# A change to a kernel

A Trainium2 kernel in raw Bass. Each change is traced through the code before it is run; then its result is given, and at the end why.

## The inputs

From the reference program:

~~~python
D_MODEL = 1024
BATCH = 1
SEQ = 256
DEPTH = 2
DEC_BATCH = 8
DEC_SEQ = 1
PAST_LEN = 1024
PAGE_SIZE = 128
N_POOL_LAYERS = (DEPTH + 1) // 2
N_NSA_LAYERS = DEPTH // 2
POOL_WINDOWS = (2, 4, 8, 16)
N_POOL_GROUPS = len(POOL_WINDOWS)
POOL_GROUP = D_MODEL // N_POOL_GROUPS
POOL_BUF = max(POOL_WINDOWS) - 1
N_HEADS = 16
HEAD_DIM = D_MODEL // N_HEADS
N_KV_HEADS = 4
GQA = N_HEADS // N_KV_HEADS
CMP_BLOCK = 32
SLC_BLOCK = 64
SLC_TOPK = 16
WINDOW = 512
Q_BLOCK = 64
N_BRANCH = 3
KV_W = N_KV_HEADS * HEAD_DIM
Q_W = N_HEADS * HEAD_DIM
NSA_IN_COLS = Q_W + 6 * KV_W + N_BRANCH * N_HEADS
FORCE_BONUS = 1000.0
D_FF = 3584
N_EXPERTS = 8
TOP_K = 2
EPS = 1e-6
NEG = -1e30
kernel_name = 'pool_nsa_hybrid_decode_step'
_drawn_inputs = setup_inputs
def setup_inputs(seed: int = 0) -> dict:
    key = jax.random.key(seed)
    k = jax.random.split(key, 24)
    f32 = jnp.float32
    n_pages = PAST_LEN // PAGE_SIZE
    n_used = DEC_BATCH * n_pages
    n_phys = n_used + n_used // 4
    win_buf = min(WINDOW, PAST_LEN)
    def nrm(kk, shape, s):
        return jax.random.normal(kk, shape, f32) * s
    page_table = jax.random.permutation(k[5], n_phys)[:n_used].astype(jnp.int32).reshape(DEC_BATCH, n_pages)
    return {
        'x_prompt': nrm(k[0], (BATCH, SEQ, D_MODEL), 1.0),
        'x_sample': nrm(k[1], (DEC_BATCH, DEC_SEQ, D_MODEL), 1.0),
        'state_pool': nrm(k[2], (N_POOL_LAYERS, DEC_BATCH, POOL_BUF, D_MODEL), 1.0),
        'cache_kv': nrm(k[3], (N_NSA_LAYERS, n_phys, PAGE_SIZE, 4, N_KV_HEADS, HEAD_DIM), 1.0),
        'state_win': nrm(k[4], (N_NSA_LAYERS, DEC_BATCH, win_buf, 2, N_KV_HEADS, HEAD_DIM), 1.0),
        'page_table': page_table,
        'norm_mix': 1.0 + nrm(k[6], (DEPTH, D_MODEL), 0.05),
        'w_pool': nrm(k[7], (N_POOL_LAYERS, N_POOL_GROUPS, POOL_GROUP, POOL_GROUP), POOL_GROUP ** -0.5),
        'pool_scale': 0.5 + nrm(k[8], (N_POOL_LAYERS, D_MODEL), 0.05),
        'w_nsa_in': nrm(k[9], (N_NSA_LAYERS, D_MODEL, NSA_IN_COLS), D_MODEL ** -0.5),
        'w_cmp_k': (1.0 + nrm(k[10], (N_NSA_LAYERS, CMP_BLOCK, N_KV_HEADS), 0.1)) / CMP_BLOCK,
        'w_cmp_v': (1.0 + nrm(k[11], (N_NSA_LAYERS, CMP_BLOCK, N_KV_HEADS), 0.1)) / CMP_BLOCK,
        'w_nsa_out': nrm(k[12], (N_NSA_LAYERS, Q_W, D_MODEL), Q_W ** -0.5),
        'norm_ffn': 1.0 + nrm(k[13], (DEPTH, D_MODEL), 0.05),
        'w_ffn_gate': nrm(k[14], (N_POOL_LAYERS, D_MODEL, D_FF), D_MODEL ** -0.5),
        'w_ffn_up': nrm(k[15], (N_POOL_LAYERS, D_MODEL, D_FF), D_MODEL ** -0.5),
        'w_ffn_down': nrm(k[16], (N_POOL_LAYERS, D_FF, D_MODEL), D_FF ** -0.5),
        'w_router': nrm(k[17], (N_NSA_LAYERS, D_MODEL, N_EXPERTS), D_MODEL ** -0.5),
        'w_moe_gate': nrm(k[18], (N_NSA_LAYERS, N_EXPERTS, D_MODEL, D_FF), D_MODEL ** -0.5),
        'w_moe_up': nrm(k[19], (N_NSA_LAYERS, N_EXPERTS, D_MODEL, D_FF), D_MODEL ** -0.5),
        'w_moe_down': nrm(k[20], (N_NSA_LAYERS, N_EXPERTS, D_FF, D_MODEL), D_FF ** -0.5),
        'norm_final': 1.0 + nrm(k[21], (D_MODEL,), 0.05),
    }
def setup_inputs(seed=0):
    import zlib
    import numpy as np
    out = dict(_drawn_inputs(seed))
    spreads = {}
    factors = {'w_cmp_k': 8.0, 'w_cmp_v': 6.163}
    for name, (base, spread) in spreads.items():
        noise = np.random.default_rng([zlib.crc32(name.encode()), seed]).standard_normal(out[name].shape)
        drawn = base * np.exp(spread * noise) if base else spread * noise
        out[name] = __import__('jax').numpy.asarray(drawn.astype(out[name].dtype))
    for name, factor in factors.items():
        out[name] = (out[name] * factor).astype(out[name].dtype)
    return out
~~~

## The kernel

This version passes the check below. Parts that the changes do not touch are left out, as marked.

~~~python
from contextlib import ExitStack
import numpy as np
import concourse.bass as bass
from concourse import mybir
F32 = mybir.dt.float32
I32 = mybir.dt.int32
ALU = mybir.AluOpType
ACT = mybir.ActivationFunctionType
AX = mybir.AxisListType.X
P = 128
D = 1024
NC = D // P
TP = 256
TS = 8
T = TP + TS
EPS = 1e-6
NEG = -1e30
POOL_WINDOWS = (2, 4, 8, 16)
POOL_BUF = 15
NH, NKV, GQA, HD = 16, 4, 4, 64
KVW = NKV * HD
QW = NH * HD
PAST = 1024
PAGE = 128
NPAGE = PAST // PAGE
CMP = 32
NCMP_P = TP // CMP
NCMP_D = PAST // CMP
SLC = 64
NSLC_D = PAST // SLC
WIN = 512
FORCE = 1000.0
SCALE = HD ** -0.5
DFF = 3584
NE = 8
FG = 512
NG = DFF // FG
FS = FG // P
NSLOT = 7
TILE = NC * FG
CAP = T // 3
NTC = 3
MAXI = NE + 8
EXPERT_TILES = 3 * NG
USES_BEFORE = 4
SLOPES = np.exp2(-8.0 * np.arange(1, NH + 1, dtype=np.float32) / NH).astype(np.float32)
# ... lines 47 to 64 left out
    kp, g, k2 = np.arange(2)[:, None, None], np.arange(4)[None, :, None], np.arange(2)[None, None, :]
# ... lines 66 to 85 left out
def const_columns():
    at, cols = 0, {}
    for name, a in constants().items():
        cols[name] = (at, a.shape[1])
        at += a.shape[1]
    return cols, at
class Steps:
    def __init__(self, eng, sem):
        self.eng, self.sem, self.n, self.per, self.it = eng, sem, 0, 0, None
    def __call__(self, ins):
        ins.then_inc(self.sem, 1)
        self.n += 1
    def settle(self):
        if self.it is None:
            self.eng.wait_ge(self.sem, self.n)
        else:
            self.eng.wait_ge(self.sem, self.it * self.per + self.n)
    def loop(self, it, per):
        self.it, self.per, self.start = it, per, self.n
    def end(self):
        assert self.n - self.start == self.per, (self.n - self.start, self.per)
        self.it = None
def bc(ap, axis, n):
    shape = list(ap.shape)
    shape.insert(axis, n)
    return ap.unsqueeze(axis).to_broadcast(shape)
def build(nc, x_prompt, x_sample, state_pool, cache_kv, state_win, page_table, norm_mix, w_pool, pool_scale,
# ... lines 113 to 117 left out
    with ctx:
        def sb(name, shape, dt=F32):
            return ctx.enter_context(nc.sbuf_tensor(name, shape, dt))
        def sem(name):
            return ctx.enter_context(nc.semaphore(name))
        mm = nc.tensor.matmul
        tr = nc.tensor.transpose
        Q_SLOT0 = (EXPERT_TILES + 3) % NSLOT
        cols, n_const = const_columns()
        cst = sb("cst", [P, n_const])
        def K(name, rows=P):
            a, n = cols[name]
            return cst[0:rows, a:a + n]
        ident = K("ident")
        ones = K("ones")
        ring = sb("ring", [P, NSLOT, TILE])
        xT = sb("xT", [P, NC, T])
        hT = sb("hT", [P, NC, T])
# ... lines 136 to 146 left out
        wb = sb("wb", [P, 2, NKV, 4])
        AR = 15800
        arena = sb("arena", [P, AR])
        banks = ctx.enter_context(nc.psum_tensor("banks", [P, 8, 512], F32))
        def carve(base, *sizes):
            out, at = [], 0
            for n in sizes:
                out.append(base[:, at:at + n])
                at += n
            assert at <= base.shape[1], (at, base.shape)
            return out
# ... lines 158 to 179 left out
        KC_, VC_, KS_, VS_, KW_, VW_ = range(6)
# ... lines 181 to 188 left out
        gd = gd_f.rearrange("p (r h) -> p r h", r=3)
        pn = pn_f.rearrange("p (r b) -> p r b", r=2)
        late = ring[:, 0:3, :].rearrange("p s n -> p (s n)")
        kb0, kb1, kb2, kt_f, kw_f, vcT_f, kcT_f = carve(late, 3072, 3072, 3072, 1024, 1024, 512, 128)
        kbuf = [kb0, kb1, kb2]
        KT = kt_f.rearrange("p (s t) -> p s t", s=2)
        KWn = kw_f.rearrange("p (c n) -> p c n", c=4)
        vcT = vcT_f.rearrange("p (b a n) -> p b a n", b=TS, a=2)
        kcT = kcT_f.rearrange("p (s a n) -> p s a n", s=2, a=2)
        PR_f, PT_f, pst_f = carve(ring[:, (Q_SLOT0 + 1) % NSLOT, :], 4 * 512, 3 * 512, 4 * 8)
        PR = PR_f.rearrange("p (s r t) -> p s r t", s=4, r=2)
        PT = PT_f.rearrange("p (s t) -> p s t", s=3)
        pst = pst_f.rearrange("p (s n r) -> p s n r", s=4, n=4)
        NEG_MAX, SUM, INV_SUM, WEIGHT = range(4)
        vcn = late[:, 9216:9216 + 2048].rearrange("p (b n) -> p b n", b=TS)
        PsT_f, PwT_f, PcT, PnT_f = carve(qz_f, 1024, 512, 128, 256)
        PsT = PsT_f.rearrange("p (c m) -> p c m", c=8)
        PwT = PwT_f.rearrange("p (c m) -> p c m", c=4)
        PnT = PnT_f.rearrange("p (r m) -> p r m", r=2)
        (_, xn_f, xe_f, mh_f, msg, ysb_f, ynat, Pm_f, Gm_f, GT, lg_f, l2_f, eq_f, oh1_f, oh2_f, sel_f, gate_f,
         posx_f, gx_f, one, ovr, items_f, yout_f) = carve(
# ... lines 210 to 242 left out
        kt_ps, kt_act, kt_dve, sc_done, comp_ps, kc_sb, kc_used = (sem(n) for n in (
            "kt_ps", "kt_act", "kt_dve", "sc_done", "comp_ps", "kc_sb", "kc_used"))
        dec_read, dec_max, dec_exp, imp_in, imp_ps, gd_ps, dprob = (sem(n) for n in (
            "dec_read", "dec_max", "dec_exp", "imp_in", "imp_ps", "gd_ps", "dprob"))
        ps_ps, ps_in, ps_max, ps_exp, pw_ready, pt_ps, pt_sb, pv_done, o_sb = (sem(n) for n in (
            "ps_ps", "ps_in", "ps_max", "ps_exp", "pw_ready", "pt_ps", "pt_sb", "pv_done", "o_sb"))
        vcn_ps, vcn_sb, pdt_ps, pdt_sb, od_ps, od_sb, wo_ps, wo_added = (sem(n) for n in (
            "vcn_ps", "vcn_sb", "pdt_ps", "pdt_sb", "od_ps", "od_sb", "wo_ps", "wo_added"))
        xn_ps, xn_act, xn_dve, lg_ps, top_gap, top_exp, sel_ready, pos_ps, table_ready = (sem(n) for n in (
            "xn_ps", "xn_act", "xn_dve", "lg_ps", "top_gap", "top_exp", "sel_ready", "pos_ps", "table_ready"))
        P_ready, G_ready, xe_ps, xe_sb, mgu_ps, msilu, mhid, mdn_ps = (sem(n) for n in (
            "P_ready", "G_ready", "xe_ps", "xe_sb", "mgu_ps", "msilu", "mhid", "mdn_ps"))
        ysb_done, gt_ps, gt_sb, yn_ps, yn_sb, so_ps, so_added, yt_ps, yt_sb = (sem(n) for n in (
            "ysb_done", "gt_ps", "gt_sb", "yn_ps", "yn_sb", "so_ps", "so_added", "yt_ps", "yt_sb"))
        dve_steps, eps_ready, wq_ready = sem("dve_steps"), sem("eps_ready"), sem("wq_ready")
        KV_TILE0 = EXPERT_TILES
        Q_TILE0 = KV_TILE0 + 3
        O_TILE0 = Q_TILE0 + 2
        assert O_TILE0 + 2 == USES_BEFORE * NSLOT
        N_PROJ = 21
        UNITS = 6 * TS
        def slot_view(s, shape):
            if shape == "up":
                return ring[:, s, :].rearrange("p (c f) -> p c f", c=NC)
            return ring[:, s, :].rearrange("p (q n) -> p q n", q=FS)
        def extra(s):
            return 16 if s in (O_TILE0 % NSLOT, (O_TILE0 + 1) % NSLOT) else 0
        def wait_tile(eng, t):
            eng.wait_ge(tile_in[t % NSLOT], 16 * (t // NSLOT + 1) + (16 if t >= O_TILE0 else 0))
        def wait_expert_tile(eng, i, j):
            s, u = j % NSLOT, j // NSLOT
            eng.wait_ge(tile_in[s], i * (16 * 3) + (16 * (USES_BEFORE + u + 1) + extra(s)))
        def ffn_tile(wg, wu, wd, j):
            g, kind = divmod(j, 3)
            if kind < 2:
                w = (wg, wu)[kind]
                return w.rearrange("(c p) f -> p c f", p=P)[:, :, g * FG:(g + 1) * FG], "up"
            return wd.rearrange("(q p) n -> p q n", p=P)[:, g * FS:(g + 1) * FS, :], "down"
        def kb_value(n):
            return sum(16 * (4 if m < 2 * TS else 9) for m in range(n % 3, n + 1, 3))
        GCOL = QW + 6 * KVW
# ... lines 284 to 286 left out
        def _(sp):
# ... lines 288 to 295 left out
            for t in range(EXPERT_TILES + 5):
# ... lines 297 to 311 left out
                else:
                    c0 = (t - Q_TILE0) * FG
                    src, shape = w_in_v[:, :, c0:c0 + FG], "up"
                sp.dma_start(slot_view(s, shape), src).then_inc(tile_in[s], 16)
                if t == 4:
                    sp.dma_start(router[:, :, :], w_router[0].rearrange("(c p) e -> p c e", p=P)).then_inc(router_in, 16)
# ... lines 318 to 322 left out
            for n in range(2):
                t = O_TILE0 + n
                g, kind = divmod(t - NSLOT, 3)
                sp.wait_ge(down_ps if kind == 2 else gu_ps, (NC if kind == 2 else FS) * (g + 1))
                for k2 in range(2):
                    r0 = (2 * n + k2) * GQA * HD
                    sp.dma_start(slot_view(t % NSLOT, "down")[HD * k2:HD * (k2 + 1)],
                                 w_nsa_out[0, r0:r0 + GQA * HD].rearrange("(g d) n -> d g n", d=HD)
                                 ).then_inc(tile_in[t % NSLOT], 16)
            sp.wait_ge(proj_ps, 12)
            sp.wait_ge(pages_in, 16)
            def load_pages(b, half, dst, c0, c1, done):
                for n in range(4):
                    at = b * NPAGE + half * 4 + n
                    pid = sp.value_load(pages[0:1, at:at + 1], min_val=0, max_val=cache_kv.shape[1] - 1)
                    src = cache_kv[0, bass.ds(pid, 1)].rearrange("o t s k d -> (o t) (s k d)")
                    sp.dma_start(dst[:, n], src[:, c0:c1]).then_inc(done, 16)
            def expert_tile(i, j, weights):
                s = j % NSLOT
                if j >= NSLOT or not isinstance(i, int):
                    g, kind = divmod(j - NSLOT if j >= NSLOT else j + 2 * NSLOT, 3)
                    back = 0 if j >= NSLOT else NG
                    sp.wait_ge(mgu_ps if kind < 2 else mdn_ps, i * NG + (g + 1 - back))
                src, shape = ffn_tile(*weights, j)
                sp.dma_start(slot_view(s, shape), src).then_inc(tile_in[s], 16)
            first = [w[0, 0] for w in (w_moe_gate, w_moe_up, w_moe_down)]
            for b in range(TS):
                for half in range(2):
                    n = 2 * b + half
                    if n >= 3:
                        sp.wait_ge(comp_ps, n - 2)
                    load_pages(b, half, kbuf[n % 3].rearrange("p (n c) -> p n c", n=4), 0, 3 * KVW, kb_in[n % 3])
                if b:
# ... lines 356 to 360 left out
            for b in range(TS):
                n = 2 * TS + b
                if b < 3:
                    sp.wait_ge(comp_ps, n - 2)
                else:
                    sp.wait_ge(od_ps, b - 2)
                for half in range(2):
                    load_pages(b, half, kbuf[n % 3][:, half * 1024:(half + 1) * 1024].rearrange("p (n c) -> p n c", n=4),
                               3 * KVW, 4 * KVW, kb_in[n % 3])
                sp.dma_start(kbuf[n % 3][:, 2048:3072].rearrange("p (c n) -> p c n", c=4),
                             state_win[0, b, :, 1].rearrange("(c p) k d -> p c (k d)", p=P)).then_inc(kb_in[n % 3], 16)
            sp.wait_ge(od_ps, TS)
            for j in range(3):
                expert_tile(0, j, first)
            sp.wait_ge(pv_done, 32)
            expert_tile(0, 4, first)
            sp.wait_ge(wo_ps, NC)
            for j in range(5, EXPERT_TILES):
                expert_tile(0, j, first)
            def dyn(w, e):
                return w[0, bass.ds(e, 1)].rearrange("o a b -> (o a) b")
            with sp.Fori(1, NE) as i:
                for j in range(EXPERT_TILES):
                    expert_tile(i, j, [dyn(w, i) for w in (w_moe_gate, w_moe_up, w_moe_down)])
# ... lines 385 to 425 left out
        def _(pe):
            def norm_sums(k):
                for half in range(2):
                    pe.wait_ge(sq_ready, 2 * k + half + 1)
                    for c in range(4 * half, 4 * half + 4):
                        last = mm(banks[:, 7, 0:T], ones, sq[:, c], start=(c == 0), stop=(c == NC - 1))
                last.then_inc(ms_ready, 1)
            def h_chunk(k, c):
                pe.wait_ge(h_ready, NC * k + c + 1)
            def keep_clock(n, bank):
                for _ in range(n):
                    mm(banks[:, bank, :], ones, cst[:, 0:512], start=True, stop=True)
# ... lines 438 to 440 left out
            for c in range(NC):
                for j in range(2):
                    tr(banks[:, c, j * P:(j + 1) * P], x_nat[:, j, c * P:(c + 1) * P], ident)
                tr(banks[:, c, TP:T], xs_nat[0:TS, c * P:(c + 1) * P], ident[0:TS, 0:TS]).then_inc(xt_ps, 1)
            pe.wait_ge(vecs_in, 6 * 16)
            pe.wait_ge(xt_dve, 3)
            tr(banks[:, 2, 0:48], vec_rows[:, :], ident[0:48, 0:48]).then_inc(vec_ps, 1)
            pe.wait_ge(xt_act, 4)
            norm_sums(0)
# ... lines 450 to 566 left out
            for h in range(NH):
                k, g = divmod(h, GQA)
                a, k2 = divmod(k, 2)
                half = slice(HD * k2, HD * (k2 + 1))
                for i in range(2):
                    at = 256 + (i * NH + h) * NCMP_P
                    last = mm(banks[:, 7 - k2, at:at + NCMP_P], qT[half, a, g, i * P:(i + 1) * P], kcp[half, a, :],
                              start=True, stop=True)
            last.then_inc(cs_ps, 1)
            pe.wait_ge(proj_act, 10)
            mm(banks[:, 2, 0:KVW], K("blk_of", NCMP_P), vcn_p[0:NCMP_P, :], start=True, stop=True).then_inc(rep_ps, 1)
            keep_clock(5, 0)
            pe.wait_ge(qz_ready, 1)
            pe.wait_ge(wb_ready, 1)
            pe.wait_ge(nat_act, 5)
            pe.wait_ge(cs_in, 1)
            pe.wait_ge(gate_e, 1)
            for r, kind in enumerate((KS_, KW_)):
                for b in range(TS):
                    for a in range(2):
                        mm(banks[:, 3, r:r + 1], qz[:, a, b], zkv[:, 2 * kind + a, TP + b:TP + b + 1],
                           start=(r == 0 and b == 0 and a == 0), stop=(b == TS - 1 and a == 1), skip_group_check=True)
            def key_unit(n):
                b, u = divmod(n, 6)
                if u < 4:
                    hf, a = divmod(u, 2)
                    m = 2 * b + hf
                    if a == 0:
                        pe.wait_ge(kb_in[m % 3], 64 * (m // 3 + 1))
                    src = kbuf[m % 3].rearrange("p (n c) -> p n c", n=4)[:, :, 2 * KVW + P * a:2 * KVW + P * (a + 1)]
                else:
                    a = u - 4
                    if a == 0:
                        pe.wait_ge(kw_in, 16 * (b + 1))
                    src = KWn[:, :, P * a:P * (a + 1)]
                if n >= 2:
                    pe.wait_ge(kt_dve if n % 2 else kt_act, (n - 2) // 2 + 1)
                for c in range(4):
                    last = tr(banks[:, 4 + n % 2, c * P:(c + 1) * P], src[:, c, :], ident)
                last.then_inc(kt_ps, 1)
            def unit_scores(n):
                b, u = divmod(n, 6)
                a, bank = (u % 2, u // 2) if u < 4 else (u - 4, 2)
                pe.wait_ge(kt_dve if n % 2 else kt_act, n // 2 + 1)
                if n == 4:
                    pe.wait_ge(vcz_ready, 2)
                mm(banks[:, bank, :], qz[:, a, b], KT[:, n % 2], start=(b == 0 and a == 0),
                   stop=(b == TS - 1 and a == 1), skip_group_check=True).then_inc(sc_done, 1)
            def compress_half(m):
                b, hf = divmod(m, 2)
                if hf == 0 and b >= 2:
                    pe.wait_ge(kc_sb, b - 1)
                v = kbuf[m % 3].rearrange("p (n c) -> p n c", n=4)
                for s in range(2):
                    for pg in range(4):
                        for a in range(2):
                            at = ((s * NPAGE + 4 * hf + pg) * 2 + a) * 8
                            last = mm(banks[:, 6 + b % 2, at:at + 8], v[:, pg, s * KVW + P * a:s * KVW + P * (a + 1)],
                                      wb[:, s, 2 * a:2 * a + 2, :], start=True, stop=True)
                last.then_inc(comp_ps, 1)
            def compressed_scores(b):
                pe.wait_ge(kc_sb, b + 1)
                for a in range(2):
                    last = mm(banks[:, 3, 32:32 + NCMP_D], qz[:, a, b], kcT[:, b % 2, a],
                              start=False, stop=(b == TS - 1 and a == 1), skip_group_check=True)
                last.then_inc(kc_used, 1)
            for n in range(UNITS):
                key_unit(n)
                if n:
                    unit_scores(n - 1)
                if n % 6 in (1, 3):
                    compress_half(2 * (n // 6) + (n % 6) // 2)
                if n % 6 == 0 and n:
                    compressed_scores(n // 6 - 1)
            unit_scores(UNITS - 1)
            compressed_scores(TS - 1)
            pe.wait_ge(cs_w, 1)
            pe.wait_ge(kc_sb, TS)
            for i in range(2):
                last = tr(banks[:, 7, P * i:P * (i + 1)], pcp_f[:, P * i:P * (i + 1)], ident)
            last.then_inc(pcT_ps, 1)
            pe.wait_ge(gates_ready, 1)
            mm(banks[:, 6, 64:112], K("spread_b", TS), gn[0:TS, 2, :], start=True, stop=True).then_inc(gd_ps, 1)
            pe.wait_ge(dec_read, 1)
            for b in range(TS):
# ... lines 652 to 656 left out
            pe.wait_ge(imp_in, 1)
            mm(banks[:, 6, 0:NSLC_D], K("same_kv"), sm16[:, 0:NSLC_D], start=True, stop=True).then_inc(imp_ps, 1)
            def where(n):
                m, r = divmod(n, 4)
                a, g = divmod(m, GQA)
                k2, i = divmod(r, 2)
                return m, a, g, k2, i, slice(HD * k2, HD * (k2 + 1))
            def prompt_scores(n):
                m, a, g, k2, i, half = where(n)
                if n >= 2:
                    pe.wait_ge(ps_in, n - 1)
                for r, kind in enumerate((KS_, KW_)):
                    last = mm(banks[:, 4 + n % 2, 256 * r:256 * r + P * (i + 1)], qT[half, a, g, i * P:(i + 1) * P],
                              zkv[half, 2 * kind + a, 0:P * (i + 1)], start=True, stop=True)
                last.then_inc(ps_ps, 1)
            def prompt_transposes(n):
                i = n % 2
                pe.wait_ge(pw_ready, n + 1)
                if n >= 2:
                    pe.wait_ge(pt_sb, n - 1)
                for r in range(2):
                    for t in range(i + 1):
                        at = (r * (i + 1) + t) * P
                        last = tr(banks[:, 2 + n % 2, at:at + P], PR[:, n % 4, r, t * P:(t + 1) * P], ident)
                last.then_inc(pt_ps, 1)
            def prompt_values(n):
                m, a, g, k2, i, half = where(n)
                if n % 4 == 0:
                    if m >= 2:
                        pe.wait_ge(o_sb, m - 1)
                    mm(banks[:, m % 2, 0:TP], vcz[:, m], pcT, start=True, stop=False, skip_group_check=True)
                pe.wait_ge(pt_sb, n + 1)
                for r, kind in enumerate((VS_, VW_)):
                    for t in range(i + 1):
                        at = (r * (i + 1) + t) * P
                        c0 = kind * KVW + (2 * a + k2) * HD
                        last = mm(banks[half, m % 2, i * P:(i + 1) * P], kvn[:, t, c0:c0 + HD],
                                  PT[:, n % 3, at:at + P], start=False, stop=(r == 1 and t == i),
                                  skip_group_check=True)
                last.then_inc(pv_done, 1)
            def decode_values(b, quarter):
                n = 2 * TS + b
                if quarter == 0:
                    pe.wait_ge(kb_in[n % 3], kb_value(n))
                hs = slice(NH * b, NH * (b + 1))
                for a in range(2):
                    out = banks[:, 6, P * a + NH * b:P * a + NH * (b + 1)]
                    if quarter == 0:
                        mm(out, vcn[0:NCMP_D, b, P * a:P * (a + 1)], PcT[0:NCMP_D, hs], start=False, stop=False,
                           skip_group_check=True)
                    for c in range(3 * quarter, 3 * quarter + 3):
                        src = kbuf[n % 3][:, c * KVW + P * a:c * KVW + P * (a + 1)]
                        prob = PsT[:, c, hs] if c < 8 else PwT[:, c - 8, hs]
                        last = mm(out, src, prob, start=False, stop=(c == 11), skip_group_check=True)
                if quarter == 3:
                    last.then_inc(od_ps, 1)
            pe.wait_ge(pcT_sb, 1)
            for n in range(35):
                if n < 32:
                    prompt_scores(n)
                if n == 1:
                    pe.wait_ge(vcn_sb, 4)
                    pe.wait_ge(dprob, 1)
                    for c in range(8):
                        last = tr(banks[:, c // 4, (c % 4) * P:(c % 4 + 1) * P], sc_s[:, c * P:(c + 1) * P], ident)
                        if c % 4 == 3:
                            last.then_inc(pdt_ps, 1)
                    for c in range(4):
                        last = tr(banks[:, 2, c * P:(c + 1) * P], sc_w[:, c * P:(c + 1) * P], ident)
                    last.then_inc(pdt_ps, 1)
                    tr(banks[0:NCMP_D, 3, 0:P], sc_c, ident)
                    for r in range(2):
                        last = tr(banks[0:TS, 3, P * (r + 1):P * (r + 2)], pn[:, r, :], ident)
                    last.then_inc(pdt_ps, 1)
                    pe.wait_ge(pdt_sb, 5)
                    for r, kind in enumerate((VS_, VW_)):
                        for a in range(2):
                            mm(banks[:, 6, P * a:P * (a + 1)], kvs[0:TS, kind * KVW + P * a:kind * KVW + P * (a + 1)],
                               PnT[0:TS, r, :], start=(r == 0 and a == 0), stop=False, skip_group_check=True)
                if 2 <= n < 34:
                    prompt_transposes(n - 2)
                if n >= 3:
                    prompt_values(n - 3)
                if 2 <= n < 34:
                    decode_values((n - 2) // 4, (n - 2) % 4)
            for c in range(2):
                wait_tile(pe, O_TILE0 + c)
            pe.wait_ge(od_sb, 1)
            for c in range(NC):
                if c >= 4:
                    pe.wait_ge(wo_added, c - 3)
                for m in range(8):
                    a, g = divmod(m, GQA)
                    last = mm(banks[:, 4 + c % 4, 0:T],
                              slot_view((O_TILE0 + a) % NSLOT, "down")[:, g, c * P:(c + 1) * P], hT[:, m],
                              start=(m == 0), stop=(m == 7))
                last.then_inc(wo_ps, 1)
# ... lines 754 to 779 left out
            def gather():
                for c in range(NC):
                    for j in range(NTC):
                        last = mm(banks[:, 6 + c // 4, (c % 4) * CAP:(c % 4 + 1) * CAP],
                                  xn[0:CAP, j, c * P:(c + 1) * P], Pm[0:CAP, j, :], start=(j == 0), stop=(j == NTC - 1))
                last.then_inc(xe_ps, 1)
# ... lines 786 to 792 left out
            def expert_up(i, g):
# ... lines 794 to 799 left out
                for kind in range(2):
                    wait_expert_tile(pe, i, 3 * g + kind)
                    w = slot_view((3 * g + kind) % NSLOT, "up")
                    for s in range(FS):
# ... lines 804 to 807 left out
            def expert_down(i, g):
                wait_expert_tile(pe, i, 3 * g + 2)
                pe.wait_ge(mhid, i * NG + (g + 1))
                w = slot_view((3 * g + 2) % NSLOT, "down")
                for d in range(NC):
                    for s in range(FS):
                        last = mm(banks[:, 4 + d // 4, (d % 4) * CAP:(d % 4 + 1) * CAP], w[:, s, d * P:(d + 1) * P],
                                  mh[:, g % 2, s], start=(g == 0 and s == 0 and d % 4 == 0),
                                  stop=(g == NG - 1 and s == FS - 1), skip_group_check=True)
                last.then_inc(mdn_ps, 1)
            OUT_BANKS = (6, 7, 1, 3)
            with pe.Fori(0, count) as i:
# ... lines 820 to 838 left out
                for c in range(NC):
                    if c >= 4:
                        pe.wait_ge(so_added, i * NC + (NC + c - 3))
                    mm(banks[:, OUT_BANKS[c % 4], 0:T], ynat[0:CAP, c * P:(c + 1) * P], GT[0:CAP, :],
                       start=True, stop=True).then_inc(so_ps, 1)
            norm_sums(4)
            for c in range(NC):
# ... lines 846 to 853 left out
        def _(act):
            fn = nc.scalar.activation
            def norm(k):
                for half in range(2):
                    fn(sq[:, 4 * half:4 * half + 4], xT[:, 4 * half:4 * half + 4], ACT.Square).then_inc(sq_ready, 1)
                act.wait_ge(ms_ready, k + 1)
                fn(rms[:, :], banks[:, 7, 0:T], ACT.Sqrt, bias=eps[:, 0:1], scale=1.0 / D).then_inc(rms_ready, 1)
            for c in range(1, NC, 2):
                act.wait_ge(xt_ps, c + 1)
                nc.scalar.copy(xT[:, c], banks[:, c, 0:T]).then_inc(xt_act, 1)
            act.wait_ge(xt_act, 4)
            act.wait_ge(xt_dve, 4)
            act.wait_ge(eps_ready, 1)
            norm(0)
            for hf in range(2):
                act.wait_ge(st_ps, hf + 1)
                nc.scalar.copy(stT_f[:, 480 * hf:480 * (hf + 1)], banks[:, hf, 0:480]).then_inc(st_sb, 1)
            for hf in range(2):
                act.wait_ge(po_ps, hf + 1)
# ... lines 873 to 883 left out
            for n in range(0, N_PROJ, 2):
                act.wait_ge(proj_ps, n + 1)
                if n < 12:
                    nc.scalar.copy(zkv[:, n], banks[:, n % 4, 0:T]).then_inc(proj_act, 1)
                elif n < 20:
                    nc.scalar.mul(qT[:, (n - 12) // GQA, (n - 12) % GQA], banks[:, n % 4, 0:T], SCALE).then_inc(proj_act, 1)
                else:
                    nc.scalar.copy(gz[0:48, :], banks[0:48, n % 4, 0:T]).then_inc(proj_act, 1)
            for w in range(0, 9, 2):
                act.wait_ge(nat_ps, w + 1)
                j, quad = divmod(w, 3)
                dst = kvn[:, j, 512 * quad:512 * (quad + 1)] if j < 2 else kvs[0:TS, 512 * quad:512 * (quad + 1)]
                nc.scalar.copy(dst, banks[0:(P if j < 2 else TS), 4 + w % 4, :]).then_inc(nat_act, 1)
            act.wait_ge(gates_ps, 1)
            fn(gn[:, 0:2], banks[:, 5, 0:96].rearrange("p (j n) -> p j n", j=2), ACT.Exp, scale=-1.0)
# ... lines 899 to 901 left out
            for n in range(0, UNITS, 2):
                act.wait_ge(kt_ps, n + 1)
                if n >= 2:
                    act.wait_ge(sc_done, n - 1)
                nc.scalar.copy(KT[:, n % 2], banks[:, 4 + n % 2, :]).then_inc(kt_act, 1)
            act.wait_ge(pcT_ps, 1)
            nc.scalar.copy(pcT, banks[:, 7, 0:TP]).then_inc(pcT_sb, 1)
            act.wait_ge(dec_max, 1)
            fn(sc_c, sc_c, ACT.Exp, bias=sm[:, 0:1], accum_out=sm[:, 3:4]).then_inc(dec_exp, 1)
            for q in range(4):
                act.wait_ge(vcn_ps, q + 1)
                nc.scalar.copy(vcn[0:NCMP_D, 2 * q:2 * q + 2].rearrange("p b n -> p (b n)"),
                               banks[0:NCMP_D, q, :]).then_inc(vcn_sb, 1)
            act.wait_ge(dec_max, 2)
            fn(sc_s, sc_s, ACT.Exp, bias=sm[:, 1:2], accum_out=sm[:, 4:5])
            fn(sc_w, sc_w, ACT.Exp, bias=sm[:, 2:3], accum_out=sm[:, 5:6]).then_inc(dec_exp, 1)
            for q, dst in enumerate((PsT_f[:, 0:512], PsT_f[:, 512:1024], PwT_f)):
                act.wait_ge(pdt_ps, q + 1)
                nc.scalar.copy(dst, banks[:, q, :]).then_inc(pdt_sb, 1)
            act.wait_ge(pdt_ps, 4)
            nc.scalar.copy(PcT[0:NCMP_D, :], banks[0:NCMP_D, 3, 0:P]).then_inc(pdt_sb, 1)
            nc.scalar.copy(PnT_f[0:TS, :], banks[0:TS, 3, P:3 * P]).then_inc(pdt_sb, 1)
            for n in range(34):
                if n < 32:
                    act.wait_ge(ps_max, n + 1)
                    width = P * (n % 2 + 1)
                    for r in range(2):
                        last = fn(PR[:, n % 4, r, 0:width], PR[:, n % 4, r, 0:width], ACT.Exp,
                                  bias=pst[:, n % 4, NEG_MAX, r:r + 1], accum_out=pst[:, n % 4, SUM, r:r + 1])
                    last.then_inc(ps_exp, 1)
                if n >= 2:
                    q = n - 2
                    width = 2 * P * (q % 2 + 1)
                    act.wait_ge(pt_ps, q + 1)
                    if q >= 3:
                        act.wait_ge(pv_done, q - 2)
                    nc.scalar.copy(PT[:, q % 3, 0:width], banks[:, 2 + q % 2, 0:width]).then_inc(pt_sb, 1)
            act.wait_ge(wo_added, NC)
            norm(3)
            for w in range(0, 6, 2):
                act.wait_ge(xn_ps, w + 1)
                nc.scalar.copy(xn[0:CAP, w // 2, 0:512], banks[0:CAP, w, :]).then_inc(xn_act, 1)
            act.wait_ge(top_gap, 1)
            fn(one[0:CAP, 6:9], one[0:CAP, 6:9], ACT.Exp).then_inc(top_exp, 1)
            def xe_copies():
                for hf in range(2):
                    nc.scalar.copy(xe[:, 4 * hf:4 * hf + 4].rearrange("p c s -> p (c s)"),
                                   banks[:, 6 + hf, 0:4 * CAP]).then_inc(xe_sb, 1)
            act.wait_ge(table_ready, 1)
# ... lines 951 to 967 left out
            for w in range(0, 6, 2):
                act.wait_ge(yt_ps, w + 1)
                rows = P if w < 4 else TS
                nc.scalar.copy(yout[0:rows, w // 2, 0:512], banks[0:rows, w, :]).then_inc(yt_sb, 1)
        @block.vector
        def _(dve):
            V = nc.vector
            tt, ts, stt, red = V.tensor_tensor, V.tensor_scalar, V.scalar_tensor_tensor, V.tensor_reduce
            step = Steps(dve, dve_steps)
            def norm(k, v):
                dve.wait_ge(rms_ready, k + 1)
                step(V.reciprocal(rstd[:, :], rms[:, :]))
                step.settle()
                for c in range(NC):
                    stt(hT[:, c], xT[:, c], vecT[:, v, c:c + 1], rstd[:, :], ALU.mult, ALU.mult).then_inc(h_ready, 1)
            V.memset(eps[:, :], EPS).then_inc(eps_ready, 1)
            for c in range(0, NC, 2):
# ... lines 985 to 994 left out
            tt(wb[:, :, :, :].rearrange("p s k n -> p (s k) n"),
               bc(wn[:, :, :].rearrange("p s k -> p (s k)"), 2, 4), bc(K("quarter"), 1, 8), ALU.mult).then_inc(wb_ready, 1)
            dve.wait_ge(h_ready, NC)
            dve.wait_ge(ms_ready, 1)
# ... lines 999 to 1004 left out
            for g, (s, w) in enumerate(zip((s2, s4[:, 0:2], s8[:, 0:2], s16), POOL_WINDOWS)):
# ... lines 1006 to 1014 left out
                step.settle()
                stt(pl[:, cs, TP:T], ssum, 1.0 / w, hT[:, cs, TP:T], ALU.mult, ALU.subtract).then_inc(pooled, 1)
                dve.wait_ge(pooled, g + 1)
            for c in range(NC):
# ... lines 1019 to 1024 left out
            def dense_adds(g):
                for d in range(NC):
                    u = NC * g + d
                    dve.wait_ge(down_ps, u + 1)
                    if g:
                        dve.wait_ge(ffn_added, u - NC + 1)
                    tt(xT[:, d], banks[:, 4 + u % 4, 0:T], xT[:, d], ALU.add).then_inc(ffn_added, 1)
# ... lines 1032 to 1043 left out
            def order_queries(q):
                wait_tile(dve, Q_TILE0 + q)
                src = slot_view(Q_SLOT0 + q, "up").rearrange("p c (k g d) -> p c k g d", k=2, g=GQA)
                dst = wq[q].rearrange("p (c g k d) -> p c g k d", c=NC, g=GQA, k=2)
                if q:
                    dve.wait_ge(wq_ready, 2)
                for k2 in range(2):
                    V.tensor_copy(dst[:, :, :, k2, :], src[:, :, k2]).then_inc(wq_ready, 1)
            dve.wait_ge(qz_zero, 1)
            order_queries(0)
# ... lines 1054 to 1093 left out
            dve.wait_ge(vcp_ps, 1)
            V.tensor_copy(vcn_p[0:NCMP_P, :], banks[0:NCMP_P, 7, 0:KVW]).then_inc(vcp_sb, 1)
            dve.wait_ge(cs_ps, 1)
            for k2 in range(2):
# ... lines 1098 to 1125 left out
            for n in range(1, UNITS, 2):
# ... lines 1127 to 1130 left out
                if n % 6 == 5:
                    b = n // 6
                    dve.wait_ge(comp_ps, 2 * b + 2)
                    if b >= 2:
                        dve.wait_ge(kc_used, b - 1)
# ... lines 1136 to 1153 left out
            step(V.tensor_copy(sc_w[:, WIN:WIN + 1], banks[:, 3, 1:2]))
            stt(sc_c, K("dist_c"), slope, banks[:, 3, 32:32 + NCMP_D], ALU.mult, ALU.add).then_inc(dec_read, 1)
            dve.wait_ge(dec_read, 1)
            red(sm[:, 0:1], sc_c, AX, ALU.max, negate=True).then_inc(dec_max, 1)
            dve.wait_ge(gd_ps, 1)
            step(tt(gd, banks[:, 6, 64:112].rearrange("p (r h) -> p r h", r=3), bc(K("is_head"), 1, 3), ALU.mult))
# ... lines 1160 to 1183 left out
            step(red(sm[:, 1:2], sc_s, AX, ALU.max, negate=True))
            red(sm[:, 2:3], sc_w, AX, ALU.max, negate=True).then_inc(dec_max, 1)
            dve.wait_ge(dec_exp, 2)
            step(V.reciprocal(sm[:, 9:11], sm[:, 4:6]))
# ... lines 1188 to 1196 left out
            def head(n):
                m, r = divmod(n, 4)
                a, g = divmod(m, GQA)
                k2, i = divmod(r, 2)
                return (2 * a + k2) * GQA + g, i
            def prompt_max(n):
                hd, i = head(n)
                width = P * (i + 1)
                dve.wait_ge(ps_ps, n + 1)
                if n >= 4:
                    dve.wait_ge(pt_ps, n - 3)
                stt(PR[:, n % 4, :, 0:width], bc(K("dist_p")[:, TP - width:TP], 1, 2), float(SLOPES[hd]),
                    banks[:, 4 + n % 2, :].rearrange("p (r t) -> p r t", r=2)[:, :, 0:width], ALU.mult, ALU.add
                    ).then_inc(ps_in, 1)
                dve.wait_ge(ps_in, n + 1)
                red(pst[:, n % 4, NEG_MAX], PR[:, n % 4, :, 0:width], AX, ALU.max, negate=True).then_inc(ps_max, 1)
            def prompt_weights(n):
                hd, i = head(n)
                width = P * (i + 1)
                o = n % 4
                dve.wait_ge(ps_exp, n + 1)
                step(V.reciprocal(pst[:, o, INV_SUM], pst[:, o, SUM]))
                step.settle()
                step(tt(pst[:, o, WEIGHT], pst[:, o, INV_SUM],
                        gn[:, i, NH:3 * NH].rearrange("p (r h) -> p r h", r=2)[:, :, hd], ALU.mult))
                step.settle()
                tt(PR[:, o, :, 0:width], PR[:, o, :, 0:width], bc(pst[:, o, WEIGHT], 2, width), ALU.mult
                   ).then_inc(pw_ready, 1)
            for n in range(36):
                if n < 32:
                    prompt_max(n)
                if 1 <= n < 33:
                    prompt_weights(n - 1)
                if n >= 7 and (n - 7) % 4 == 0:
                    m = (n - 7) // 4
                    dve.wait_ge(pv_done, 4 * m + 4)
                    V.tensor_copy(hT[:, m, 0:TP], banks[:, m % 2, 0:TP]).then_inc(o_sb, 1)
            dve.wait_ge(od_ps, TS)
            for a in range(2):
                for k2 in range(2):
                    half = slice(HD * k2, HD * (k2 + 1))
                    v = banks[half, 6, P * a:P * (a + 1)].rearrange("p (b k g) -> p k g b", b=TS, k=NKV)
                    last = V.tensor_copy(hT[half, 4 * a:4 * (a + 1), TP:T], v[:, 2 * a + k2])
            last.then_inc(od_sb, 1)
            for c in range(NC):
                dve.wait_ge(wo_ps, c + 1)
                tt(xT[:, c], banks[:, 4 + c % 4, 0:T], xT[:, c], ALU.add).then_inc(wo_added, 1)
            dve.wait_ge(wo_added, NC)
            norm(3, V_FFN1)
            for w in range(1, 6, 2):
                dve.wait_ge(xn_ps, w + 1)
                V.tensor_copy(xn[0:CAP, w // 2, 512:1024], banks[0:CAP, w, :]).then_inc(xn_dve, 1)
            R = slice(0, CAP)
# ... lines 1250 to 1311 left out
            def code_of(i):
                return dve.value_load(items[0:1, i:i + 1] if isinstance(i, int) else items[0:1, bass.ds(i, 1)],
                                      min_val=0, max_val=3 * NE - 1)
            def places(code):
                for j in range(NTC):
                    last = ts(Pm[R, j], K("iota_s", CAP), posc[R, j, bass.ds(code, 1)], None, ALU.is_equal)
                last.then_inc(P_ready, 1)
# ... lines 1319 to 1348 left out
INPUTS = ["x_prompt", "x_sample", "state_pool", "cache_kv", "state_win", "page_table", "norm_mix", "w_pool",
          "pool_scale", "w_nsa_in", "w_cmp_k", "w_cmp_v", "w_nsa_out", "norm_ffn", "w_ffn_gate", "w_ffn_up",
          "w_ffn_down", "w_router", "w_moe_gate", "w_moe_up", "w_moe_down", "norm_final"]
OUTPUTS = [(1, TP, D), (TS, 1, D), (1, 1, POOL_BUF, D), (1, TS, POOL_BUF, D), (1, 1, TP, 4, NKV, HD),
           (1, TS, 1, 4, NKV, HD), (1, 1, TP, 2, NKV, HD), (1, TS, WIN, 2, NKV, HD)]
def kernel(**inputs):
# ... lines 1355 to 1358 left out
    for name in INPUTS:
        a = np.ascontiguousarray(inputs[name])
        arrays["in_" + name] = a
        args.append(nc.dram_tensor("in_" + name, a.shape, mybir.dt.from_np(a.dtype), kind="ExternalInput").ap())
    table = np.concatenate(list(constants().values()), axis=1)
    arrays["in_consts"] = table
    args.append(nc.dram_tensor("in_consts", table.shape, F32, kind="ExternalInput").ap())
    for i, shape in enumerate(OUTPUTS):
        args.append(nc.dram_tensor(f"out_{i}", shape, F32, kind="ExternalOutput").ap())
# ... lines 1368 to 1371 left out
~~~

## The check

Each version is built for the chip and then run in the instruction-level simulator with its race detector on. The run must end, and the outputs must be finite and agree with the reference within bounds. A version can fail by a data race, a semaphore race, a deadlock, NaN or inf, wrong values, a read of memory that it has not written, or a refusal by the build. The simulator fills memory that was never written with NaN and refuses most reads of bytes that still belong to an earlier tile.

## Change 1, to the kernel above

~~~diff
--- before.py
+++ after.py
@@ -195,7 +195,7 @@
         KWn = kw_f.rearrange("p (c n) -> p c n", c=4)
         vcT = vcT_f.rearrange("p (b a n) -> p b a n", b=TS, a=2)
         kcT = kcT_f.rearrange("p (s a n) -> p s a n", s=2, a=2)
-        PR_f, PT_f, pst_f = carve(ring[:, (Q_SLOT0 + 1) % NSLOT, :], 4 * 512, 3 * 512, 4 * 8)
+        PR_f, PT_f, pst_f, odn = carve(ring[:, (Q_SLOT0 + 1) % NSLOT, :], 4 * 512, 3 * 512, 4 * 8, KVW)
         PR = PR_f.rearrange("p (s r t) -> p s r t", s=4, r=2)
         PT = PT_f.rearrange("p (s t) -> p s t", s=3)
         pst = pst_f.rearrange("p (s n r) -> p s n r", s=4, n=4)
@@ -254,6 +254,7 @@
             "P_ready", "G_ready", "xe_ps", "xe_sb", "mgu_ps", "msilu", "mhid", "mdn_ps"))
         ysb_done, gt_ps, gt_sb, yn_ps, yn_sb, so_ps, so_added, yt_ps, yt_sb = (sem(n) for n in (
             "ysb_done", "gt_ps", "gt_sb", "yn_ps", "yn_sb", "so_ps", "so_added", "yt_ps", "yt_sb"))
+        od_nat, odt_ps = sem("od_nat"), sem("odt_ps")
         dve_steps, eps_ready, wq_ready = sem("dve_steps"), sem("eps_ready"), sem("wq_ready")
         KV_TILE0 = EXPERT_TILES
         Q_TILE0 = KV_TILE0 + 3
@@ -372,7 +373,7 @@
             sp.wait_ge(od_ps, TS)
             for j in range(3):
                 expert_tile(0, j, first)
-            sp.wait_ge(pv_done, 32)
+            sp.wait_ge(odt_ps, TS)
             expert_tile(0, 4, first)
             sp.wait_ge(wo_ps, NC)
             for j in range(5, EXPERT_TILES):
@@ -575,7 +576,6 @@
             last.then_inc(cs_ps, 1)
             pe.wait_ge(proj_act, 10)
             mm(banks[:, 2, 0:KVW], K("blk_of", NCMP_P), vcn_p[0:NCMP_P, :], start=True, stop=True).then_inc(rep_ps, 1)
-            keep_clock(5, 0)
             pe.wait_ge(qz_ready, 1)
             pe.wait_ge(wb_ready, 1)
             pe.wait_ge(nat_act, 5)
@@ -612,30 +612,31 @@
                     pe.wait_ge(vcz_ready, 2)
                 mm(banks[:, bank, :], qz[:, a, b], KT[:, n % 2], start=(b == 0 and a == 0),
                    stop=(b == TS - 1 and a == 1), skip_group_check=True).then_inc(sc_done, 1)
-            def compress_half(m):
+            def compress_half(m, s):
                 b, hf = divmod(m, 2)
-                if hf == 0 and b >= 2:
+                if s == 0 and hf == 0 and b >= 2:
                     pe.wait_ge(kc_sb, b - 1)
                 v = kbuf[m % 3].rearrange("p (n c) -> p n c", n=4)
-                for s in range(2):
-                    for pg in range(4):
-                        for a in range(2):
-                            at = ((s * NPAGE + 4 * hf + pg) * 2 + a) * 8
-                            last = mm(banks[:, 6 + b % 2, at:at + 8], v[:, pg, s * KVW + P * a:s * KVW + P * (a + 1)],
-                                      wb[:, s, 2 * a:2 * a + 2, :], start=True, stop=True)
-                last.then_inc(comp_ps, 1)
+                for pg in range(4):
+                    for a in range(2):
+                        at = ((s * NPAGE + 4 * hf + pg) * 2 + a) * 8
+                        last = mm(banks[:, 6 + b % 2, at:at + 8], v[:, pg, s * KVW + P * a:s * KVW + P * (a + 1)],
+                                  wb[:, s, 2 * a:2 * a + 2, :], start=True, stop=True)
+                if s == 1:
+                    last.then_inc(comp_ps, 1)
             def compressed_scores(b):
                 pe.wait_ge(kc_sb, b + 1)
                 for a in range(2):
                     last = mm(banks[:, 3, 32:32 + NCMP_D], qz[:, a, b], kcT[:, b % 2, a],
                               start=False, stop=(b == TS - 1 and a == 1), skip_group_check=True)
                 last.then_inc(kc_used, 1)
+            keep_clock(4, 0)
             for n in range(UNITS):
                 key_unit(n)
                 if n:
                     unit_scores(n - 1)
-                if n % 6 in (1, 3):
-                    compress_half(2 * (n // 6) + (n % 6) // 2)
+                if 1 <= n % 6 <= 4:
+                    compress_half(2 * (n // 6) + (n % 6 - 1) // 2, (n - 1) % 6 % 2)
                 if n % 6 == 0 and n:
                     compressed_scores(n // 6 - 1)
             unit_scores(UNITS - 1)
@@ -698,20 +699,27 @@
                 n = 2 * TS + b
                 if quarter == 0:
                     pe.wait_ge(kb_in[n % 3], kb_value(n))
+                    if b >= 2:
+                        pe.wait_ge(od_sb, b - 1)
                 hs = slice(NH * b, NH * (b + 1))
-                for a in range(2):
-                    out = banks[:, 6, P * a + NH * b:P * a + NH * (b + 1)]
-                    if quarter == 0:
-                        mm(out, vcn[0:NCMP_D, b, P * a:P * (a + 1)], PcT[0:NCMP_D, hs], start=False, stop=False,
-                           skip_group_check=True)
-                    for c in range(3 * quarter, 3 * quarter + 3):
-                        src = kbuf[n % 3][:, c * KVW + P * a:c * KVW + P * (a + 1)]
-                        prob = PsT[:, c, hs] if c < 8 else PwT[:, c - 8, hs]
-                        last = mm(out, src, prob, start=False, stop=(c == 11), skip_group_check=True)
+                out = banks[0:NH, 6 + b % 2, 0:KVW]
+                if quarter == 0:
+                    for r, kind in enumerate((VS_, VW_)):
+                        mm(out, PnT[0:TS, r, hs], kvs[0:TS, kind * KVW:(kind + 1) * KVW], start=(r == 0), stop=False)
+                    mm(out, PcT[0:NCMP_D, hs], vcn[0:NCMP_D, b, :], start=False, stop=False)
+                for c in range(3 * quarter, 3 * quarter + 3):
+                    prob = PsT[:, c, hs] if c < 8 else PwT[:, c - 8, hs]
+                    last = mm(out, prob, kbuf[n % 3][:, c * KVW:(c + 1) * KVW], start=False, stop=(c == 11))
                 if quarter == 3:
                     last.then_inc(od_ps, 1)
+            def decode_outputs(b):
+                pe.wait_ge(od_nat, b + 1)
+                for a in range(2):
+                    last = tr(banks[:, 6 + b % 2, KVW + NH * a:KVW + NH * (a + 1)], odn[0:NH, P * a:P * (a + 1)],
+                              ident[0:NH, 0:NH])
+                last.then_inc(odt_ps, 1)
             pe.wait_ge(pcT_sb, 1)
-            for n in range(35):
+            for n in range(36):
                 if n < 32:
                     prompt_scores(n)
                 if n == 1:
@@ -729,19 +737,18 @@
                         last = tr(banks[0:TS, 3, P * (r + 1):P * (r + 2)], pn[:, r, :], ident)
                     last.then_inc(pdt_ps, 1)
                     pe.wait_ge(pdt_sb, 5)
-                    for r, kind in enumerate((VS_, VW_)):
-                        for a in range(2):
-                            mm(banks[:, 6, P * a:P * (a + 1)], kvs[0:TS, kind * KVW + P * a:kind * KVW + P * (a + 1)],
-                               PnT[0:TS, r, :], start=(r == 0 and a == 0), stop=False, skip_group_check=True)
                 if 2 <= n < 34:
                     prompt_transposes(n - 2)
-                if n >= 3:
+                if 3 <= n < 35:
                     prompt_values(n - 3)
                 if 2 <= n < 34:
                     decode_values((n - 2) // 4, (n - 2) % 4)
+                if n >= 7 and n % 4 == 3:
+                    decode_outputs(n // 4 - 1)
             for c in range(2):
                 wait_tile(pe, O_TILE0 + c)
-            pe.wait_ge(od_sb, 1)
+            pe.wait_ge(od_sb, TS)
+            pe.wait_ge(o_sb, 8)
             for c in range(NC):
                 if c >= 4:
                     pe.wait_ge(wo_added, c - 3)
@@ -921,7 +928,7 @@
             act.wait_ge(pdt_ps, 4)
             nc.scalar.copy(PcT[0:NCMP_D, :], banks[0:NCMP_D, 3, 0:P]).then_inc(pdt_sb, 1)
             nc.scalar.copy(PnT_f[0:TS, :], banks[0:TS, 3, P:3 * P]).then_inc(pdt_sb, 1)
-            for n in range(34):
+            for n in range(35):
                 if n < 32:
                     act.wait_ge(ps_max, n + 1)
                     width = P * (n % 2 + 1)
@@ -929,13 +936,19 @@
                         last = fn(PR[:, n % 4, r, 0:width], PR[:, n % 4, r, 0:width], ACT.Exp,
                                   bias=pst[:, n % 4, NEG_MAX, r:r + 1], accum_out=pst[:, n % 4, SUM, r:r + 1])
                     last.then_inc(ps_exp, 1)
-                if n >= 2:
+                if 2 <= n < 34:
                     q = n - 2
                     width = 2 * P * (q % 2 + 1)
                     act.wait_ge(pt_ps, q + 1)
                     if q >= 3:
                         act.wait_ge(pv_done, q - 2)
                     nc.scalar.copy(PT[:, q % 3, 0:width], banks[:, 2 + q % 2, 0:width]).then_inc(pt_sb, 1)
+                if n >= 6 and n % 4 == 2:
+                    b = n // 4 - 1
+                    act.wait_ge(od_ps, b + 1)
+                    if b:
+                        act.wait_ge(odt_ps, b)
+                    nc.scalar.copy(odn[0:NH, :], banks[0:NH, 6 + b % 2, 0:KVW]).then_inc(od_nat, 1)
             act.wait_ge(wo_added, NC)
             norm(3)
             for w in range(0, 6, 2):
@@ -1222,7 +1235,7 @@
                 step.settle()
                 tt(PR[:, o, :, 0:width], PR[:, o, :, 0:width], bc(pst[:, o, WEIGHT], 2, width), ALU.mult
                    ).then_inc(pw_ready, 1)
-            for n in range(36):
+            for n in range(37):
                 if n < 32:
                     prompt_max(n)
                 if 1 <= n < 33:
@@ -1231,13 +1244,15 @@
                     m = (n - 7) // 4
                     dve.wait_ge(pv_done, 4 * m + 4)
                     V.tensor_copy(hT[:, m, 0:TP], banks[:, m % 2, 0:TP]).then_inc(o_sb, 1)
-            dve.wait_ge(od_ps, TS)
-            for a in range(2):
-                for k2 in range(2):
-                    half = slice(HD * k2, HD * (k2 + 1))
-                    v = banks[half, 6, P * a:P * (a + 1)].rearrange("p (b k g) -> p k g b", b=TS, k=NKV)
-                    last = V.tensor_copy(hT[half, 4 * a:4 * (a + 1), TP:T], v[:, 2 * a + k2])
-            last.then_inc(od_sb, 1)
+                if n >= 8 and n % 4 == 0:
+                    b = n // 4 - 2
+                    dve.wait_ge(odt_ps, b + 1)
+                    for k2 in range(2):
+                        half = slice(HD * k2, HD * (k2 + 1))
+                        v = banks[half, 6 + b % 2, KVW:KVW + 48].rearrange("p (a x) -> p a x", a=2)
+                        last = V.tensor_copy(hT[half, :, TP + b].rearrange("p (a g) -> p a g", a=2),
+                                             v[:, :, GQA * k2:GQA * (k2 + 1)])
+                    last.then_inc(od_sb, 1)
             for c in range(NC):
                 dve.wait_ge(wo_ps, c + 1)
                 tt(xT[:, c], banks[:, 4 + c % 4, 0:T], xT[:, c], ALU.add).then_inc(wo_added, 1)
~~~

### Trace

1. Hunks in order.
- Carve: `odn` (256 fp32) added in ring slot (Q_SLOT0+1)%7 = (3+1)%7 = 4.
- New semaphores `od_nat`, `odt_ps`.
- SP: expert tile 4 waits `odt_ps >= 8` instead of `pv_done >= 32`.
- PE: `keep_clock(5, 0)` removed; `keep_clock(4, 0)` placed before the unit loop; bank 0.
- `compress_half(m, s)` split by s; banks 6/7; `comp_ps`, `kc_sb`.
- `decode_values`: output now `banks[0:16, 6 + b % 2, 0:256]`, operands swapped, wait on `od_sb`.
- `decode_outputs`: transposes `odn` into columns 256:288 of bank 6+b%2; `od_nat`, `odt_ps`.
- PE loop runs 36 trips; seed matmuls at n == 1 removed; output projection waits `od_sb >= 8`, `o_sb >= 8`.
- ACT loop runs 35 trips; copies PSUM into `odn`.
- DVE loop runs 37 trips; per-b copy into `hT[:, :, TP + b]`; `od_sb` now counts 8.

2. Space. 2048 + 1536 + 32 + 256 = 3872 <= TILE = 4096, so the `carve` assert holds. Slot 4 earlier held the query tile Q_TILE0 = 24 +1 = 25 (25 % 7 = 4); `odn` is first written far after `order_queries`, behind `od_ps`.

3. `keep_clock(4, 0)`. It writes bank 0 with `start=True`, now after the waits on `nat_act`, `cs_in`, `gate_e`. It carried no waits. `unit_scores(0)` then writes bank 0 with `start=(b == 0 and a == 0)`, overwriting. The Trainium skill, "TensorE: Matmul & The Clock Gate", states that matmuls start and end in program order, so the filler lands first. A later position only gains waits against earlier readers of bank 0.

4. `compress_half` schedule. n=1: m=0, s=0. n=2: m=0, s=1. n=3: m=1, s=0. n=4: m=1, s=(3%6)%2=1. n=7: m=2, s=0. n=46: m=15, s=1. All 16 halves get both s; `comp_ps` reaches 16. `kbuf[m % 3]` was waited for in `key_unit` at a == 0 (n%6 = 0 or 2), earlier. SP's refill m+3 waits `comp_ps >= m+1`, raised on s=1 after both `key_unit` reads of that buffer. Can PE stall on it? `key_unit(8)` needs m=3, which needs `comp_ps >= 1`, given at n=2. DVE at n=5 needs `comp_ps >= 2`, given at n=4. No cycle.

5. `decode_values` accumulation. Quarter 0 opens with `start=(r == 0)`, K=8, M=16, N=256; then `PcT[0:32, hs]` against `vcn[0:32, b, :]`; then 12 chunks. All operands start at partition 0. `PnT`, `PcT`, `PsT`, `PwT` are covered by `pdt_sb >= 5`, `vcn` by `vcn_sb >= 4`, both at n == 1. Row m of the output is head m of sample b, the transpose of the old layout. Could another `start=True` clear the group's bits? b=0 occupies trips n=2..5 in bank 6. `decode_outputs(0)` comes at n=7 in bank 6, while b=1 accumulates in bank 7; b=2 opens bank 6 at n=10. b=7: n=30..33 in bank 7, `decode_outputs(6)` at n=31 in bank 6, `decode_outputs(7)` at n=35. No open group is hit.

6. Earlier users of banks 6 and 7. Bank 7: ACT's `pcT` copy, closed by `pe.wait_ge(pcT_sb, 1)`. Bank 6: DVE reads of `gd` and importance columns precede `dprob`, the wait that also guarded the removed seeds at n == 1 (lines partly left out). The removed seeds carried no waits; `pdt_sb >= 5` stays.

7. Bank chain per b. PE group, `od_ps` = b+1; ACT copy waits `od_ps >= b+1`, raises `od_nat`; PE transposes wait `od_nat >= b+1`, raise `odt_ps`; DVE waits `odt_ps >= b+1`, raises `od_sb`; PE at b+2 waits `od_sb >= b+1`. Every pair of engines on one bank is ordered. `odn` rewrite for b waits `odt_ps >= b`, after the transposes of b-1 read it. The output projection writes banks 6, 7 at c=2, 3 after `od_sb >= 8`.

8. Deadlock? ACT n=6 (b=0) needs `od_ps >= 1`, PE n=5. PE n=7 needs `od_nat >= 1`, ACT n=6, whose earlier work needs `ps_max >= 7` (DVE n=6, needs PE n=6), `pt_ps >= 5` (PE n=6), `pv_done >= 2` (PE n=4). DVE n=8 needs `odt_ps >= 1`, PE n=7, after `prompt_max(8)` (PE n=8 start) and `prompt_weights(7)` (ACT n=7). PE n=10 needs `od_sb >= 1`, DVE n=8. Last: ACT n=34 (b=7) needs `od_ps >= 8` (n=33), `odt_ps >= 7` (n=31); PE n=35; DVE n=36 gives b=7. DVE n=35 gives m=7, `o_sb` = 8. All counts are met.

9. SP tile 4 overwrites slot 4 (`PR`, `PT`, `pst`, `odn`). `odt_ps` = 8 fires at PE n=35, after `prompt_values(31)` at n=34 in matmul order, and after ACT's last `odn` write through `od_nat`. The new wait implies the old.

10. What the transposes write. `at = KVW + NH * a`: a=0 columns 256:272, a=1 columns 272:288. Element [p, 256 + 16a + m] = odn[m, 128a + p]. Partition half k2 is kv head 2a+k2, so the needed heads are m = (2a+k2)*4+g, column offset 16a + 8a + 4k2 + g = 24a + 4k2 + g.

11. What DVE reads. `KVW:KVW + 48` split `(a x)` with a=2 gives x=24, stride 24; `v[:, :, GQA*k2 : GQA*(k2+1)]` addresses offset 24a + 4k2 + g. Does the 48-wide view read unwritten columns 288:304? a=0: offsets 0..7; a=1: k2=0 24..27, k2=1 28..31. The largest is 31, column 287, inside the written range. The formula equals step 10, so the values are the right heads. The parent view ends at column 304 <= 512.

12. Destination. `hT[half, :, TP + b]` is [64, 8]; the split gives m = 4a+g, matching `divmod(m, GQA)` in the output projection and the old `hT[half, 4a:4(a+1)]`. Source and destination share partitions 0:64 or 64:128; shapes [64, 2, 4]. Neighbour DVE copies write `hT[:, m, 0:TP]`, disjoint columns. `od_sb` sits on the second copy; the Trainium skill, "PSUM — Partial Sum Buffer", gives the VectorE queue as strict FIFO, and the two copies touch disjoint partitions. The moved write is earlier than before, yet after `odt_ps`, so after PE's projection reads of `hT`.

13. Operand legality. Transpose input `odn[0:16, 128 cols]` in SBUF, identity 16×16, fp32 output [128, 16] in PSUM: the same form as the `xs_nat[0:TS]` transpose, within one bank. The new matmuls drop `skip_group_check`; each group has one start and one stop over an identical region [0:16, 0:256], and the transposes run after the stop. Other matmuls between go to other banks. The check's own rules are not printed. ACT copy PSUM to SBUF, fp32, same partitions: legal.

14. `kbuf` reuse. SP waits `od_ps >= b-2` before refilling buffer of b-3 and `od_ps >= 8` before tiles 0..2; `od_ps` still fires on the last matmul reading `kbuf`, `vcn` included.

15. Weighing. No printed line yields a race, a stall or a wrong index. The riskiest new access is DVE's stride-24 read of bank 6+b%2: it stays in columns 256:288, is ordered after the transposes by `dve.wait_ge(odt_ps, b + 1)`, and is protected from the next group by `pe.wait_ge(od_sb, b - 1)`. Residual risk lies in the group check and in left-out lines. The version is expected to pass.

Verdict before the run: it passes the check (chance of passing: 80 in 100).

### Result

The version passed the check.

## Why change 1 passed

A near version failed with a data race:

~~~text
RaceCondition: Single-core race (core 0)
WRITE(ring) without proper synchronization with prior op READ(ring) which is PE instruction #1979, but this WRITE is only synchronized with PE instructions through #1978. The current op is SDMA packets on HWDGE queue of SP (qSPDynamicHW) engines 0,1,2,3,4,5,6,7,8,9,10,11,12,13,14,15 (#196 on engine 0).
Prior Instruction I-4893 :  PE Matmult wait:S[od_nat]>=8 out=[dt.float32@banks_set+3840:[[4096, 128], [1, 16]]] in=[dt.float32@cst_set:[[2805, 16], [1, 16]], dt.float32@ring_set+20000:[[28672, 16], [1, 128]]] start_tensor_calc=True stop_tensor_calc=True is_transpose=True tile_size=(32, 128) tile_position=(0, 0) 
[cut]
~~~

From that version to this one:

~~~diff
--- before.py
+++ after.py
@@ -374,5 +374,5 @@
             for j in range(3):
                 expert_tile(0, j, first)
-            sp.wait_ge(pv_done, 32)
+            sp.wait_ge(odt_ps, TS)
             expert_tile(0, 4, first)
             sp.wait_ge(wo_ps, NC)
~~~

The exposed place is ring slot 4. The change carves `odn` there beside `PR`, `PT` and `pst`, and SP later refills the whole slot with `expert_tile(0, 4, first)`. The last PE reader of the slot is no longer `prompt_values(31)` at n=34, which brings `pv_done` to 32. It is now the transpose pair of `decode_outputs(7)` at n=35, which reads `odn`.

The rule comes from the code and the message: the refill must be ordered after the slot's last reader, for example by a wait on a semaphore raised by that reader or, as matmuls end in program order, by a later matmul. `sp.wait_ge(odt_ps, TS)` does that, because `odt_ps` reaches 8 on the last of those transposes.

The near version kept `sp.wait_ge(pv_done, 32)`. Its message names an SP queue write to `ring` (tile 4 is the only DMA that SP issues between that wait and `sp.wait_ge(wo_ps, NC)`) against I-4893, a transpose waiting `od_nat >= 8` and reading `ring_set+20000`. That offset is 4 × 4096 + 2048 + 1536 + 32 = 20000, the start of `odn`. Its output 3840 = 7 × 512 + 256 is bank 7, a=0, and the wait `od_nat >= 8` makes it b=7. The DMA was synchronized with PE only through #1978, and this read is #1979.

In the kernel before the change, `pv_done >= 32` sufficed because `odn` did not exist. The effect on a chip was not run.

The trace in hindsight. Step 9 decided it: `odt_ps` = 8 fires at PE n=35, after `prompt_values(31)` at n=34 and after the last `odn` copy. Step 15 named DVE's stride-24 read as the riskiest access; the near run failed on the slot 4 refill instead.

The pass settles, for the simulator, the group-check doubt of steps 13 and 15 and the column mapping of steps 10 and 11. Step 6 rested on left-out DVE lines that raise `dprob`. Step 3 rested on left-out earlier users of bank 0. Step 12's order against PE's projection reads of `hT` rested on left-out lines.

To carry over. When a change carves a new buffer out of a ring slot that a later DMA refills, find the slot's new last reader and check that the refill waits until that reader is complete, for example on a semaphore raised by that reader at its final count.
